# A change to a kernel

A Trainium2 kernel in raw Bass. Each change is traced through the code before it is run; then its result is given, and at the end why.

## The inputs

From the reference program:

~~~python
D_MODEL = 1024
BATCH = 1
SEQ = 256
DEPTH = 1
ATT_Q_HEADS = 8
ATT_KV_HEADS = 2
ATT_HEAD_DIM = 64
WINDOW = 128
ATT_BLOCK = 128
GLA_HEADS = 4
GLA_DK = 64
GLA_DV = 128
GLA_GATE_RANK = 16
GLA_GATE_NORMALIZER = 16.0
GLA_CHUNK = 64
N_EXPERTS = 32
TOP_K = 4
D_EXPERT = 1024
SWIGLU_LIMIT = 7.0
SWIGLU_ALPHA = 1.702
MOE_BLOCK = 128
NORM_EPS = 1e-6
ATT_WIDTH = ATT_Q_HEADS * ATT_HEAD_DIM
ATT_KV_WIDTH = ATT_KV_HEADS * ATT_HEAD_DIM
GLA_K_WIDTH = GLA_HEADS * GLA_DK
GLA_V_WIDTH = GLA_HEADS * GLA_DV
MIX_WIDTH = ATT_WIDTH + GLA_V_WIDTH
IN_SPLITS = (ATT_WIDTH, ATT_KV_WIDTH, ATT_KV_WIDTH, GLA_K_WIDTH, GLA_K_WIDTH, GLA_V_WIDTH, GLA_V_WIDTH, GLA_GATE_RANK)
IN_WIDTH = 2 * ATT_WIDTH + 2 * ATT_KV_WIDTH + 2 * GLA_K_WIDTH + 2 * GLA_V_WIDTH + GLA_GATE_RANK - ATT_WIDTH
HEAD_DIM = 64
D_MIX = D_MODEL
RG_WIDTH = 3 * D_MIX // 8
HG_WIDTH = 3 * D_MIX // 8
SC_WIDTH = D_MIX - RG_WIDTH - HG_WIDTH
RG_HEADS = RG_WIDTH // HEAD_DIM
HG_HEADS = HG_WIDTH // HEAD_DIM
def setup_inputs(seed=0):
    out = dict(first_inputs(seed))
    for name, value in second_inputs(seed + 1).items():
        if name != "x":
            out[name + "_2"] = value
    for name, value in third_inputs(seed + 2).items():
        if name != "x":
            out[name + "_3"] = value
    return out
def setup_inputs(seed=0):
    import zlib
    import numpy as np
    out = dict(_drawn_inputs(seed))
    spreads = {}
    factors = {'rg_b_r_2': 8.0, 'rg_b_i_2': 5.813}
    for name, (base, spread) in spreads.items():
        noise = np.random.default_rng([zlib.crc32(name.encode()), seed]).standard_normal(out[name].shape)
        drawn = base * np.exp(spread * noise) if base else spread * noise
        out[name] = __import__('jax').numpy.asarray(drawn.astype(out[name].dtype))
    for name, factor in factors.items():
        out[name] = (out[name] * factor).astype(out[name].dtype)
    return out
~~~

## The kernel

This version passes the check below. Parts that the changes do not touch are left out, as marked.

~~~python
from contextlib import ExitStack
import numpy as np
import concourse.bass as bass
from concourse import mybir
F32 = mybir.dt.float32
F32R = mybir.dt.float32r
I32 = mybir.dt.int32
ALU = mybir.AluOpType
ACT = mybir.ActivationFunctionType
AX = mybir.AxisListType
MUL, ADD, SUB, MAX, MIN = ALU.mult, ALU.add, ALU.subtract, ALU.max, ALU.min
T = 256
# ... lines 13 to 18 left out
NE = 32
# ... lines 20 to 27 left out
EPS = 1e-6
# ... lines 29 to 117 left out
class Plan:
    def __init__(self, nc, ctx, A, out):
# ... lines 120 to 122 left out
        self.ps = [ctx.enter_context(nc.psum_tensor(f"bank{i}", [128, 512], F32)) for i in range(8)]
# ... lines 124 to 134 left out
    def cc(self, name):
        tile, a, n = CONST_COLS[name]
        return self.t[tile][:, a:a + n]
# ... lines 138 to 142 left out
        self.drains, self.held, self.before, self.of = {}, {}, {}, {}
# ... lines 144 to 150 left out
    def up(self, name, *key, frees=None, by=1):
        sem = self.sem(name)
        c = self.counts[name]
        c.n += by
        if key:
            if key in c.value:
                raise ValueError(f"{name} {key} twice")
            c.value[key] = c.n
        if frees is not None:
            self.drains[frees] = (name, c.n)
        return sem, by
    def at(self, name, *key):
        sem = self.sem(name)
        if not key:
            return sem, self.counts[name].n
        known = self.counts[name].known
        return sem, (1 if known is None else known[key])
    def total(self, name):
        return self.sem(name), self.counts[name].total
    def mark(self, name, *key):
        self.sem(name)
        self.counts[name].value[key] = self.counts[name].n
    def mm(self, *key):
        return self.at("mm_done", *key)
    def act(self, *key):
        return self.at("act_done", *key)
    def dve(self, *key):
        return self.at("dve_done", *key)
    def pool(self, *key):
        return self.at("pool_done", *key)
    def MM(self, *key):
        return self.up("mm_done", *key)
    def ACT(self, *key, frees=None):
        return self.up("act_done", *key, frees=frees)
    def DVE(self, *key, frees=None):
        return self.up("dve_done", *key, frees=frees)
    def POOL(self, *key):
        return self.up("pool_done", *key)
    def bank(self, e, *key, hold=False):
        b = self.rotation.pop(0)
        if not hold:
            self.rotation.append(b)
        old, self.held[b] = self.held.get(b), key
        self.of[key] = b
        if old is not None and self.known_drain is not None:
            name, value = self.known_drain[old]
            e.wait_ge(self.sem(name), value)
        return self.ps[b]
    def release(self, *key):
        self.rotation.append(self.of[key])
    def got(self, *key):
        return self.ps[self.of[key]]
# ... lines 203 to 245 left out
def met(k, e, *name, of=("mm_done", "unit_done", "act_done", "dve_done", "pool_done")):
    for flag in of:
        e.wait_ge(*k.at(flag, "meet", *name))
def meet(k, e, own, *name):
    for flag in own:
        k.mark(flag, "meet", *name)
    met(k, e, *name)
PE_, ACT_, DVE_, POOL_ = ("mm_done", "unit_done"), ("act_done",), ("dve_done",), ("pool_done",)
# ... lines 254 to 303 left out
def unit_mm(k, e, bank, u, xhi, xlo, tok=(), parts=None):
# ... lines 305 to 326 left out
def quarters():
    return [(b, h) for b in range(2) for h in range(2)]
def quarter(a, b, h):
    return a[:, b, h * 512:(h + 1) * 512]
# ... lines 331 to 333 left out
        for i, bank in enumerate(banks):
# ... lines 335 to 341 left out
def upper_act(k, e, nm, gain, bias, hi, n=KC, key="hi", frees=False):
    for c in range(n):
# ... lines 344 to 346 left out
        inc = k.ACT(nm, key, c, frees=(nm, "turn", c // 2) if frees else None)
# ... lines 348 to 353 left out
def value_dve(k, e, nm, gain, bias, c, *key):
    x, src = k.t["x"][:, c, :], k.got(nm, "turn", c // 2)[:, c % 2 * 256:(c % 2 + 1) * 256]
    inc = k.DVE(*key, frees=(nm, "turn", c // 2))
# ... lines 357 to 374 left out
    mv = k.t["moments"]
    e.wait_ge(*k.dve(nm, "var", b))
    e.activation(mv[:, b, 1:2], mv[:, b, 1:2], ACT.Sqrt).then_inc(*k.ACT(nm, "std", b))
def square_dve(k, e, nm, b):
    q = k.t["quart"]
    e.wait_ge(*k.act(nm, "sq", b, 1))
    e.wait_ge(*k.dve())
    e.scalar_tensor_tensor(k.t["moments"][:, b, 1:2], q[:, 2 * b:2 * b + 1], EPS, q[:, 2 * b + 1:2 * b + 2], ADD, ADD).then_inc(*k.DVE(nm, "var", b))
def inverse_dve(k, e, nm, b):
    mv = k.t["moments"]
    e.wait_ge(*k.act(nm, "std", b))
    e.reciprocal(mv[:, b, 1:2], mv[:, b, 1:2]).then_inc(*k.DVE(nm, "shift", b))
# ... lines 387 to 389 left out
def rms_squares_act(k, e, nm, each):
    t = k.t
    for b in range(2):
        for h in range(2):
            e.wait_ge(*each(b, h))
            squares_act(k, e, nm, quarter(t["xa"], b, h), b, h, quarter(t["unit"], b, h))
        root_act(k, e, nm, b)
def rms_unit_dve(k, e, nm, b):
    t, mv = k.t, k.t["moments"]
    inverse_dve(k, e, nm, b)
    e.wait_ge(*k.dve())
    for h in range(2):
        e.tensor_scalar(quarter(t["unit"], b, h), quarter(t["xa"], b, h), mv[:, b, 1:2], None, MUL).then_inc(*k.DVE(nm, "unit", b, h))
def rms_dve(k, e, nm, add=None):
# ... lines 404 to 412 left out
def chain_act(k, e, nm, src, done, then):
    e.activation(k.t["warm"], k.cc("ident")[:, 0:1], ACT.Sqrt).then_inc(*k.ACT())
    for b in range(2):
        for h in range(2):
            e.wait_ge(*done(b, h))
            squares_act(k, e, nm, src(b, h), b, h, quarter(k.t["scrap"], b, h))
        root_act(k, e, nm, b)
    k.mark("act_done", "meet", nm)
    rms_squares_act(k, e, then, lambda b, h: k.dve(nm, "x", b, h))
    met(k, e, nm)
def chain_dve(k, e, nm, src, row, then, frees=None):
    t, mv = k.t, k.t["moments"]
    def scaled(b, h):
        if frees:
            e.wait_ge(*k.act(nm, "sq", b, h))
        e.tensor_tensor(quarter(t["unit"], b, h), src(b, h), row[:, h * 512:(h + 1) * 512], MUL).then_inc(*k.DVE(frees=frees and frees(b, h)))
    def add(b):
        inverse_dve(k, e, nm, b)
        e.wait_ge(*k.dve())
        for h in range(2):
            e.scalar_tensor_tensor(quarter(t["xa"], b, h), quarter(t["unit"], b, h), mv[:, b, 1:2], quarter(t["xa"], b, h), MUL, ADD).then_inc(*k.DVE(nm, "x", b, h))
    for h in range(2):
        scaled(0, h)
    if not frees:
        scaled(1, 0)
    square_dve(k, e, nm, 0)
    add(0)
    if frees:
        scaled(1, 0)
    scaled(1, 1)
    square_dve(k, e, nm, 1)
    add(1)
    meet(k, e, DVE_, nm)
    square_dve(k, e, then, 0)
    rms_unit_dve(k, e, then, 0)
    square_dve(k, e, then, 1)
    rms_unit_dve(k, e, then, 1)
# ... lines 450 to 482 left out
def acc_free(k, nm):
    for b in range(2):
        for h in range(2):
            k.release(nm, "acc", b, h)
# ... lines 487 to 535 left out
    bank = k.bank(e, nm)
# ... lines 537 to 555 left out
        bank = k.bank(e, nm, c)
# ... lines 557 to 604 left out
    e.tensor_tensor_scan(k.t[f"{nm}P{r}"], k.cc(f"r{r}")[:, 0:n * 256], flat(g), 0.0, MUL, ADD).then_inc(*k.DVE(nm, "sums", r))
# ... lines 606 to 623 left out
        key = (nm, "score", li, c, par)
        out, bank = D[:, par, c:c + w, :, :].rearrange("p c b s -> p (c b) s"), k.got(*key)[:, 0:w * 256].rearrange("p (b s) -> p b s", s=128)
# ... lines 626 to 637 left out
        key = (nm, "score", 8, c, par)
# ... lines 639 to 678 left out
    one = [("b_ada", 6 * DM)] + [(n, DM) for n in ("g_pre_mix", "g_post_mix", "g_pre_ffn", "g_post_ffn")] \
# ... lines 680 to 688 left out
def lay_params(k, g, names, early, ctx):
    rows, where = 0, []
# ... lines 691 to 723 left out
def params_dve(k, e, g):
    PT, PR, _ = k.plist[g]
# ... lines 726 to 774 left out
    bank = k.bank(e, "ada", i)
# ... lines 776 to 783 left out
    row = k.t[f"row{i % 2}"]
    if i in ROW_TILES:
        bank = k.bank(e, "gate", i)
# ... lines 787 to 824 left out
    bank = k.bank(e, "gate", i)
    e.wait_ge(*k.act("ada", i))
    e.matmul(bank[:, :], k.t["pick"], late_row(k, i)).then_inc(*k.MM("flip", i))
def late_gate_pool(k, e):
    g, bias, gain = k.t["g2"], k.t["unit"][:, 1, :], k.t["g1"]
    e.wait_ge(*k.mm("pre2", "turn", 3))
    for out, row in ((bias, k.A["b_ada"][0][5 * DM:6 * DM]), (gain, k.A["g_post_ffn"][0])):
# ... lines 832 to 836 left out
    e.tensor_tensor(g, g, gain, MUL).then_inc(*k.POOL("g2", "done"))
# ... lines 838 to 895 left out
    bank = k.bank(e, "b1T")
# ... lines 897 to 901 left out
    bank = k.bank(e, "late params")
    for g in (1, 2):
        e.wait_ge(*k.total(f"params{g}"))
        for i, rows in enumerate(k.plist[g][1]):
            t = e.transpose(bank[:, (2 * g - 2 + i) * 128:(2 * g - 1 + i) * 128], rows, k.cc("ident"))
    t.then_inc(*k.MM("late params"))
def turned_dve(k, e):
# ... lines 909 to 911 left out
    for g in (1, 2):
        inc = k.DVE("params", g, frees=("late params",) if g == 2 else None)
# ... lines 914 to 920 left out
def in_unit_act(k, e, n):
# ... lines 922 to 925 left out
    bank = k.got("w_in", n)
    inc = k.ACT("in", n, frees=None if g in (2, 7, 8) else ("w_in", n))
# ... lines 928 to 952 left out
def keys_dve(k, e):
    e.wait_ge(*k.act("v"))
    bank = k.got("w_in", 5)
    for half in range(2):
        src = bank[64 - half * 64:128 - half * 64, 0:256]
        inc = k.DVE("keys", frees=("w_in", 5)) if half else k.DVE()
# ... lines 959 to 970 left out
    bank = k.bank(e, "gla", "gate")
# ... lines 972 to 1074 left out
def gla_keep_dve(k, e, l):
    S = k.t["S"]
# ... lines 1077 to 1079 left out
    for c in range(2):
        e.wait_ge(*k.mm("gla", "score", l, c))
        for par in range(2):
            key = ("gla", "score", l, c, par)
            bank, h = k.got(*key), 2 * c + par
            inc = k.DVE("gla", "keep", l, c, par, frees=key)
# ... lines 1086 to 1096 left out
        bank = k.bank(e, "gla", "out", h0)
# ... lines 1098 to 1211 left out
def gate_rows_act(k, e, sem, at, gain):
    for i, row in enumerate((k.A["b_ada"][0][at:at + DM], k.A[gain][0])):
        e.dma_start(k.t["scrap"][:, i, :], row.partition_broadcast(128)).then_inc(*k.up(sem, by=16))
def row_gate_dve(k, e, n, sem, last):
    g, rows = k.t[n], k.t["scrap"]
    e.wait_ge(*k.total(sem))
    e.wait_ge(*k.act("grow", last))
    e.tensor_tensor(g, g, rows[:, 0, :], ADD).then_inc(*k.DVE())
    e.wait_ge(*k.dve())
    e.tensor_tensor(g, g, rows[:, 1, :], MUL).then_inc(*k.DVE(n, "done"))
# ... lines 1222 to 1231 left out
def swa_scores_pe(k, e, x):
# ... lines 1233 to 1238 left out
        g, cc = gs[a // 2], a % 2
# ... lines 1240 to 1243 left out
    for par in range(2):
        e.matmul(banks[par][:, :].rearrange("p (a k) -> p a k", k=nk), t["swaident"], over(t["swamask"][:, 256 - nk:256], w),
                 start=False, stop=True, skip_group_check=True).then_inc(*k.MM("swa", "s", x, par))
# ... lines 1247 to 1256 left out
def swa_exp_act(k, e, x):
# ... lines 1258 to 1261 left out
    for i in range(2 * w):
        par, a = divmod(i, w)
        inc = k.ACT(frees=("swa", "s", x, par)) if a == w - 1 else k.ACT()
        e.activation(t[f"sap{x % 2}"][:, i * nk:(i + 1) * nk], k.got("swa", "s", x, par)[:, a * nk:(a + 1) * nk], ACT.Exp,
                     bias=t[f"smx{x}"][:, i:i + 1], accum_out=t[f"ssm{x}"][:, i:i + 1]).then_inc(*inc)
# ... lines 1267 to 1275 left out
def swa_diag_pool(k, e, x):
    w = 2 * swa_shape(x)[3]
    e.wait_ge(*k.dve("swa", "r", x))
    e.tensor_tensor(k.t[f"sdg{x}"], over(k.cc("ident"), w), along(k.t[f"ssm{x}"][:, 0:w], 128), MUL).then_inc(*k.POOL("swa", "d", x))
# ... lines 1280 to 1283 left out
        bank = k.bank(e, "swa", "t", x, par)
# ... lines 1285 to 1302 left out
    bank = k.bank(e, "swa", "pv", x)
# ... lines 1304 to 1327 left out
    acc = acc_banks(k, e, "w_out")
# ... lines 1329 to 1413 left out
    sb("S", 128, 4, 3, 128), sb("og", 128, 4, 256)
# ... lines 1415 to 1439 left out
GROUPS = [(p, s) for p in range(NE) for s in range(2 if p in WIDE else 1)]
# ... lines 1441 to 1443 left out
OF = [[n for n, (q, _) in enumerate(GROUPS) if q == p] for p in range(NE)]
def route_pe(k, e):
    t = k.t
    bank = k.bank(e, "logits4")
# ... lines 1448 to 1457 left out
    bank = k.bank(e, "logits")
# ... lines 1459 to 1464 left out
    bank, tri, one = k.bank(e, "places"), k.cc("tri"), t["one1"]
# ... lines 1466 to 1485 left out
    t, one = k.t, k.t["one1"]
    perm = t["perm"][0:NE, :]
    if c == 0:
        bank = k.bank(e, "gT")
# ... lines 1490 to 1498 left out
        bank = k.bank(e, "perm")
# ... lines 1500 to 1502 left out
def bias2_pe(k, e):
    t = k.t
    for b, hf in quarters():
        e.matmul(k.bank(e, "b2", b, hf)[:, :], t["gT"][:, b * 128:(b + 1) * 128], t["b2"][:, hf * 512:(hf + 1) * 512]).then_inc(*k.MM("b2", b, hf))
def bias2_dve(k, e):
    e.wait_ge(*k.dve())
    for b, hf in quarters():
        av = quarter(k.t["acc"], b, hf)
        e.wait_ge(*k.mm("b2", b, hf))
        e.tensor_tensor(av, k.got("b2", b, hf)[:, :], av, ADD).then_inc(*k.DVE(frees=("b2", b, hf)))
# ... lines 1513 to 1527 left out
def route_dve(k, e):
    t = k.t
    L, mask, gates, st = t["L"], t["mask2"][:, :, 0:NE], t["gates"], t["st"]
# ... lines 1531 to 1550 left out
    bank = k.got("places")
# ... lines 1552 to 1559 left out
    both = slice(0, 2 * NE)
    e.tensor_copy(t["cnt"], bank[:, 2 * NE:3 * NE]).then_inc(*k.DVE())
    e.scalar_tensor_tensor(t["keys"], bank[both, 2 * NE:3 * NE], 32.0, k.cc("keyrow")[both, :], MUL, ADD).then_inc(*k.DVE())
    e.scalar_tensor_tensor(st[both, 8:9], bank[both, 3 * NE:3 * NE + 1], 32.0, k.cc("keycol")[both, :], MUL, ADD).then_inc(*k.DVE(frees=("places",)))
    e.wait_ge(*k.dve())
    e.tensor_scalar(t["keys"], t["keys"], st[both, 8:9], None, ALU.is_gt).then_inc(*k.DVE())
    e.wait_ge(*k.dve())
    e.tensor_reduce(st[both, 9:10], t["keys"], AX.X, ADD).then_inc(*k.DVE())
    e.wait_ge(*k.dve())
    e.tensor_scalar(t["perm"], k.cc("ranks")[both, :], st[both, 9:10], None, ALU.is_equal).then_inc(*k.DVE("perm"))
# ... lines 1570 to 1572 left out
    e.tensor_reduce(st[:, 2:4], gates, AX.X, ADD).then_inc(*k.DVE())
    e.wait_ge(*k.dve())
    e.reciprocal(st[:, 2:4], st[:, 2:4]).then_inc(*k.DVE())
# ... lines 1576 to 1578 left out
    e.tensor_tensor(gates, gates, along(st[:, 2:4], NE), MUL).then_inc(*k.DVE("gates"))
    one = slice(0, NE)
    e.tensor_tensor(t["keys"][one, :], t["perm"][one, :], k.cc("capof")[one, :], MUL).then_inc(*k.DVE())
    e.wait_ge(*k.dve())
    e.tensor_reduce(st[one, 10:11], t["keys"][one, :], AX.X, ADD).then_inc(*k.DVE())
    e.wait_ge(*k.dve())
    e.tensor_scalar(t["caps"], k.cc("ident")[one, one], st[one, 10:11], None, MUL).then_inc(*k.DVE("caps"))
    e.wait_ge(*k.mm("perm"))
    bank = k.got("perm")[:, :].rearrange("p (i e) -> p i e", i=16)
# ... lines 1588 to 1593 left out
    e.tensor_reduce(st[:, 4:5], t["cnt"], AX.X, MAX).then_inc(*k.DVE())
    e.wait_ge(*k.dve())
    e.tensor_scalar(t["count"], st[:, 4:5], -0.5, 0.0, ADD, MAX).then_inc(*k.DVE("count"))
def mark_dve(k, e, n):
    t, (p, s) = k.t, GROUPS[n]
    if n >= 3:
        e.wait_ge(*k.mm("G", n - 3))
# ... lines 1601 to 1613 left out
    bank = k.bank(e, "xs", n)
# ... lines 1615 to 1627 left out
    bank = k.bank(e, "xg", n)
# ... lines 1629 to 1632 left out
def select_g_pe(k, e, n):
    bank = k.bank(e, "G", n)
# ... lines 1635 to 1637 left out
    m.then_inc(*k.MM("G", n))
# ... lines 1639 to 1648 left out
def select_g_act(k, e, n):
    if n >= 5:
        e.wait_ge(*k.mm("scatter", n - 5))
    e.wait_ge(*k.mm("G", n))
    e.activation(k.t[f"G{n % 5}"], k.got("G", n)[:, 0:256], ACT.Copy).then_inc(*k.ACT("G", n, frees=("G", n)))
# ... lines 1654 to 1657 left out
def up_pe(k, e, p, c, banks):
    t, m = k.t, k.up_load(p, c // 2)
    if c == 0:
        e.wait_ge(*k.act("xg", OF[p][-1]))
# ... lines 1662 to 1676 left out
def bias_pe(k, e, p, banks):
    t = k.t
    for n in OF[p]:
        if SLIM[n]:
            for q in range(4):
                rows = slice(q % 2 * NE, (q % 2 + 1) * NE)
# ... lines 1683 to 1685 left out
        for j in range(2):
            rows = slice(j * NE, (j + 1) * NE)
# ... lines 1688 to 1699 left out
        bank = k.got("up", n, j)
        e.tensor_scalar(t[f"sx{j}"], bank[:, 0:512:2], 7.0, None, MIN).then_inc(*k.DVE("gate", "x", n, j))
        e.tensor_scalar(a[:, j * 256:(j + 1) * 256], bank[:, 1:512:2], 7.0, -7.0, MIN, MAX).then_inc(*k.DVE(frees=("up", n, j)))
# ... lines 1703 to 1710 left out
        before = [m for m in range(n) if UPS[m] > j]
# ... lines 1712 to 1715 left out
def turn_a_pe(k, e, n):
    bank = k.bank(e, "aT", n)
    e.wait_ge(*k.dve("gate", n))
    for c in range(2 if SLIM[n] else 4):
        a = k.t[f"ab{n % 3}"][:, c * 128:(c + 1) * 128] if SLIM[n] else k.t[f"ab{n % 3}"][:, c:512:4]
        i = e.transpose(bank[:, c * 128:(c + 1) * 128], a, k.cc("ident"))
# ... lines 1722 to 1727 left out
def down_pe(k, e, p, half, banks):
    m = k.down_load(p, half)
    if half == 0:
        e.wait_ge(*k.act("aT", OF[p][-1]))
    W = k.expert_slot(m).rearrange("p (r n) -> p r n", r=4)
    e.wait_ge(*k.expert_landed(m))
    for n in OF[p]:
        for r in range(4):
            if SLIM[n]:
                a = k.t[f"aT{n % 3}"][:, half, r * 32:(r + 1) * 32]
                for h in range(4):
                    q = e.matmul(banks[n][h * 32:(h + 1) * 32, 0:256], a, W[:, r, h * 256:(h + 1) * 256], start=half + r == 0, stop=half + r == 4, skip_group_check=True)
                continue
            a = k.t[f"aT{n % 3}"][:, r, half * CAP:(half + 1) * CAP]
            for h in range(2):
                q = e.matmul(banks[n][h * CAP:(h + 1) * CAP, :], a, W[:, r, h * 512:(h + 1) * 512], start=half + r == 0, stop=half + r == 4, skip_group_check=True)
    q.then_inc(*k.up("expert_used"))
def down_act(k, e, n):
# ... lines 1746 to 1748 left out
    e.activation(k.t[f"Y{n % 3}"][:, 0:COLS[n]], k.got("down", n)[:, 0:COLS[n]], ACT.Copy).then_inc(*k.ACT("Y", n, frees=("down", n)))
def scatter_pe(k, e, n):
    t = k.t
    e.wait_ge(*k.act("Y", n))
    if SLIM[n]:
        for q in range(4):
            bank, rows = k.bank(e, "back", n, q), slice(q * 32, (q + 1) * 32)
            for b in range(2):
                i = e.matmul(bank[:, b * 256:(b + 1) * 256], t[f"G{n % 5}"][rows, b * 128:(b + 1) * 128], t[f"Y{n % 3}"][rows, 0:256])
            i.then_inc(*k.MM("back", n, q))
        k.mark("mm_done", "scatter", n)
        return
    for b in range(2):
        for h in range(2):
            bank, half = k.bank(e, "back", n, b, h), slice(h * CAP, (h + 1) * CAP)
            e.matmul(bank[:, :], t[f"G{n % 5}"][half, b * 128:(b + 1) * 128], t[f"Y{n % 3}"][half, :]).then_inc(*k.MM("back", n, b, h))
    k.mark("mm_done", "scatter", n)
def scatter_dve(k, e, n, *key):
    e.wait_ge(*k.dve())
    if SLIM[n]:
        for q in range(4):
# ... lines 1770 to 1778 stand in the diff
            av, bank = k.t["acc"][:, b, h * 512:(h + 1) * 512], k.got("back", n, b, h)[:, :]
            e.wait_ge(*k.mm("back", n, b, h))
            if n == 0:
# ... lines 1782 to 1787 stand in the diff
        if p < NE:
            ups = {n: [k.bank(e, "up", n, j, hold=True) for j in range(UPS[n])] for n in OF[p]}
        for c in range(KC):
            if p < NE:
                up_pe(k, e, p, c, ups)
            if p == 0:
                route_rest_pe(k, e, c)
            if p == LATE_AT and c == 5:
                turned_pe(k, e)
                for i in LATE:
# ... lines 1798 to 1800 left out
            if c == 1 and p >= 1:
                for n in OF[p - 1]:
                    turn_a_pe(k, e, n)
            elif c == 3 and p >= 2:
                for n in OF[p - 2]:
                    scatter_pe(k, e, n)
            elif c == 4 and p + 1 < NE:
                for n in OF[p + 1]:
                    select_x_pe(k, e, n)
                for n in OF[p + 1] + (OF[0] if p == 0 else []):
                    select_g_pe(k, e, n)
            elif c == 6 and p + 1 < NE:
                for n in OF[p + 1]:
                    turn_x_pe(k, e, n)
        if p < NE:
            bias_pe(k, e, p, ups)
# ... lines 1817 to 1822 stand in the diff
        if p < NE:
            for n in OF[p]:
# ... lines 1825 to 1832 stand in the diff
def experts_act(k, e):
    for p in range(NE + 1):
        if p >= 1:
            for n in OF[p - 1]:
                turn_a_act(k, e, n)
        if p + 1 < NE:
            for n in OF[p + 1]:
                select_x_act(k, e, n)
            for n in OF[p + 1] + (OF[0] if p == 0 else []):
                select_g_act(k, e, n)
# ... lines 1843 to 1845 left out
            for n in OF[p + 1]:
                turn_x_act(k, e, n)
        if p < NE:
            for n in OF[p]:
# ... lines 1850 to 1852 left out
        if p >= 1:
            for n in OF[p - 1]:
                down_act(k, e, n)
    k.mark("act_done", "meet", "experts")
    return over_count(k, e)
def experts_dve(k, e):
    e.wait_ge(*k.dve())
    for n in OF[0]:
        mark_dve(k, e, n)
    for p in range(NE + 1):
        if p + 1 < NE:
            for n in OF[p + 1]:
# ... lines 1865 to 1871 stand in the diff
            bias2_dve(k, e)
        if p < NE:
            for n in OF[p]:
# ... lines 1875 to 1881 stand in the diff
    if s < NSLOT // 2:
        for j in range(k.last_load - NSLOT, k.last_load):
            if j % NSLOT // 2 == s:
                _, _, _, flag, key = k.loads[j]
                e.wait_ge(*(k.lo_at(key) if flag == "lo_done" else k.at(flag, *key)))
        return
    halves = [(2 * s - NSLOT + i) % NP for i in range(2)]
    e.wait_ge(*k.used(max(u for u in range(k.last_dense + 1) if u % NP in halves)))
def experts_sp(k, e):
    expert = [0] * NE
# ... lines 1892 to 1917 left out
def overflow_sp(k, e):
# ... lines 1919 to 1921 left out
    e.wait_ge(*k.expert_free(NE * 6 - 1))
    with e.If(e.value_load(t["count"][0:1, 0:1], min_val=0, max_val=T) >= 1):
        for x in range(NE):
            W1, W2 = wview(k.A["w_mlp1"][0, x]), wview(k.A["w_mlp2"][0, x])
            for h in range(4):
                if x or h:
                    e.wait_ge(*(k.at("slow_mm_done", x, "up", h - 1) if h else k.at("slow_mm_done", x - 1, "down", 1)))
                e.dma_start(wt, W1[:, :, h * 512:(h + 1) * 512]).then_inc(*k.up("slow_in", x, "up", h, by=16))
            for hf in range(2):
                e.wait_ge(*(k.at("slow_mm_done", x, "down", 0) if hf else k.at("slow_mm_done", x, "up", 3)))
# ... lines 1932 to 1940 stand in the diff
        met(k, e, "experts")
        for x in range(NE):
            for h in range(4):
                e.wait_ge(*k.at("slow_in", x, "up", h))
                for j in range(2):
                    bank = ps[j]
                    if h:
                        e.wait_ge(*k.at("slow_dve_done", x, h - 1, j))
                    elif x:
                        e.wait_ge(*k.at("slow_dve_done", x - 1, "down", 1, 1))
# ... lines 1951 to 1955 left out
                k.mark("slow_mm_done", x, "up", h)
            e.wait_ge(*k.at("slow_dve_done", x, 3, 1))
            for hf in range(2):
                e.wait_ge(*k.at("slow_in", x, "down", hf))
                for b in range(2):
                    if hf:
                        e.wait_ge(*k.at("slow_dve_done", x, "down", 0, b))
                    for c in range(KC):
                        m = e.matmul(ps[2 + b][:, :], act[:, c, b * 128:(b + 1) * 128], wt[:, c, :], start=c == 0, stop=c == KC - 1)
                    m.then_inc(*k.up("slow_mm_done", x, "down", hf, b))
                k.mark("slow_mm_done", x, "down", hf)
        e.wait_ge(*k.at("slow_dve_done", NE - 1, "down", 1, 1))
def overflow_act(k, e, past):
    t = k.t
    with e.If(past >= 1):
        met(k, e, "experts")
        for x in range(NE):
            for h in range(4):
                for j in range(2):
# ... lines 1975 to 1981 stand in the diff
    with e.If(past >= 1):
        met(k, e, "experts")
        gov = t["gov"]
        e.tensor_tensor(gov, t["posm"], over(t["caprow"], 2), ALU.is_gt).then_inc(*k.up("slow_dve_done"))
        e.wait_ge(*k.at("slow_dve_done"))
        e.tensor_tensor(gov, gov, t["gates"], MUL).then_inc(*k.up("slow_dve_done"))
        e.wait_ge(*k.at("slow_dve_done"))
        e.tensor_scalar(gov, gov, 0.5, None, MUL).then_inc(*k.up("slow_dve_done"))
        for x in range(NE):
            for h in range(4):
                for j in range(2):
                    bank, c, out = ps[j], 4 * h + 2 * j, t["s_act"][:, 2 * h + j, :]
                    e.wait_ge(*k.at("slow_mm_done", x, h, j))
                    if h + j == 0 and x:
                        e.wait_ge(*k.at("slow_mm_done", x - 1, "down", 1))
                    e.wait_ge(*k.at("slow_dve_done"))
                    e.tensor_tensor(t["s_x"], bank[:, 0:256], b1T[:, c:c + 1, x].to_broadcast([128, 256]), ADD).then_inc(*k.up("slow_dve_done"))
                    e.tensor_tensor(out, bank[:, 256:512], b1T[:, c + 1:c + 2, x].to_broadcast([128, 256]), ADD).then_inc(*k.up("slow_dve_done"))
                    e.wait_ge(*k.at("slow_dve_done"))
                    e.tensor_scalar(t["s_x"], t["s_x"], 7.0, None, MIN).then_inc(*k.up("slow_dve_done", x, h, j, "x"))
                    e.tensor_scalar(out, out, 7.0, -7.0, MIN, MAX).then_inc(*k.up("slow_dve_done"))
                    e.wait_ge(*k.at("slow_act_done", x, h, j))
                    e.wait_ge(*k.at("slow_dve_done"))
                    e.scalar_tensor_tensor(t["s_x"], t["s_th"], 1.0, t["s_x"], ADD, MUL).then_inc(*k.up("slow_dve_done"))
                    e.wait_ge(*k.at("slow_dve_done"))
# ... lines 2007 to 2067 stand in the diff
    k.border("overflow")
    k.wide = k.t["expert"][:, NSLOT // 2, :].rearrange("p (k n) -> p k n", k=KC)
    with ExitStack() as ci:
        bi = lambda name, *sh: k.sb(name, sh, F32, ci)
        bi("htok", 128, 2, DM)
        bi("mask2", 128, 2, 2 * NE)
        for n in ("L", "gates", "posm", "gov", "gatp", "posp"):
            bi(n, 128, 2, NE)
        bi("st", 128, 16), bi("gT", NE, 512), bi("cnt", 128, NE), bi("caprow", 128, NE)
        bi("keys", 2 * NE, NE), bi("perm", 2 * NE, NE), bi("caps", NE, NE)
        k.sb("idx", [1, NE], I32, ci)
        for i in range(3):
            bi(f"P{i}", 128, 2, CAP), bi(f"Pg{i}", 128, 2, 128), bi(f"aT{i}", 128, 4, 128)
            bi(f"xg{i}", 128, KC, CAP)
        for i in range(2):
            k.t[f"xs{i}"] = flat(k.t["unit"])[:, i * 512:(i + 1) * 512]
        bi("best", 128, 2, 8), bi("whichf", 128, 2, 8), k.sb("which", [128, 2, 8], mybir.dt.uint32, ci)
        for i in range(5):
            bi(f"G{i}", 128, 256)
        for i in range(2):
            bi(f"sx{i}", 128, 256), bi(f"sh{i}", 128, 256)
        share = bi("share", 128, 3072)
        k.t["parts"] = share[:, 0:256]
# ... lines 2091 to 2099 stand in the diff
MIX_ORDER = (0, 3, 1, 2)
HEADS_A, HEADS_B = (0, 1, 6, 7), (2, 3, 4, 5)
def z_unit_pe(k, e, n):
    t, g = k.t, Z_ORDER[n]
    unit_mm(k, e, k.bank(e, "w_in_2", n), k.first["w_in_2"] + n, t["a2_hi"], t["a2_lo"], [j for j in range(2) if 2 * g + j in Z_TOK])
def z_unit_act(k, e, n):
    u = k.first["w_in_2"] + n
    split_act(k, e, u + 3)
    e.wait_ge(*k.used(u))
    e.activation(flat(pair(k.t["z"], Z_ORDER[n])), k.got("w_in_2", n)[:, :], ACT.Copy).then_inc(*k.ACT("z", n, frees=("w_in_2", n)))
# ... lines 2110 to 2124 left out
def heads2_act(k, e, nm, rt):
    e.wait_ge(*k.mm(nm))
    e.activation(rt, k.got(nm)[:, 0:256], ACT.Sqrt, bias=k.t["hg_sm"][:, 9:10]).then_inc(*k.ACT(nm, "rt", frees=(nm,)))
def rows_half_pe(k, e, acc, u, xhi, xlo, b, first):
# ... lines 2129 to 2133 left out
    for c in range(2):
        for w, x in ((hi, xhi), (hi, xlo), (lo, xhi)):
            for h in range(2):
                m = e.matmul(acc[b, h][:, :], x[:, c, b * 128:(b + 1) * 128], w[:, c, h * 512:(h + 1) * 512], start=fresh, stop=False, skip_group_check=True)
# ... lines 2138 to 2140 left out
def block2_pe(k, e):
    t = k.t
    turn_rows_pe(k, e, "mix2", done=k.dve)
    first_units_pe(k, e, [k.bank(e, "w_in_2", n) for n in range(2)], k.first["w_in_2"], ((), ()), "mix2", t["a2_hi"], t["a2_lo"])
# ... lines 2145 to 2147 left out
    acc, u = acc_banks(k, e, "w_out_2"), k.first["w_out_2"]
# ... lines 2149 to 2155 left out
        bank = k.bank(e, "hg", "out", c)
# ... lines 2157 to 2198 left out
def block2_act(k, e):
# ... lines 2200 to 2215 left out
    e.wait_ge(*k.dve("mix2", "lo", 3))
# ... lines 2217 to 2224 left out
    for c in range(3):
        e.activation(t["u"][:, c, :], t["z"][:, c, :], ACT.Identity, bias=cb[:, c:c + 1], scale=cw[:, 9 + c:10 + c]).then_inc(*k.ACT("rg", "tap", c))
# ... lines 2227 to 2251 left out
def between_act(k, e, li):
# ... lines 2253 to 2264 left out
    if li == 1:
# ... lines 2266 to 2271 left out
        for c in range(3):
            half = sm[:, 21 + c:22 + c]
            e.activation(t["a"][:, c, :], t["r"][:, c, :], ACT.Exp, bias=half, scale=half).then_inc(*k.ACT())
        e.wait_ge(*k.act())
        for c in range(3):
            half = sm[:, 21 + c:22 + c]
            e.activation(t["r"][:, c, :], t["r"][:, c, :], ACT.Tanh, bias=half, scale=half).then_inc(*k.ACT())
        e.activation(t["rb2"], t["a"], ACT.Square).then_inc(*k.ACT("rg", "t"))
    elif li == 2:
        e.wait_ge(*k.dve("rg", "b2"))
        e.activation(t["rb2"], t["rb2"], ACT.Sqrt, scale=-1.0).then_inc(*k.ACT("rg", "beta"))
# ... lines 2283 to 2286 left out
def small2_dve(k, e):
# ... lines 2288 to 2290 left out
    e.memset(sm[:, 9:10], EPS).then_inc(*k.DVE())
# ... lines 2292 to 2405 left out
    nlam, e1, zz, z2, acc = [sm[:, 3 * i:3 * i + 3] for i in range(5)]
# ... lines 2407 to 2430 left out
def add_sums_dve(k, e, nm, done, sums):
    def add(b, h):
        xa = quarter(k.t["xa"], b, h)
        e.wait_ge(*done(b, h))
        e.tensor_tensor(xa, k.got(sums, "acc", b, h)[:, :], xa, ADD).then_inc(*k.DVE(nm, "x", b, h, frees=(sums, "acc", b, h)))
# ... lines 2436 to 2438 left out
    acc = acc_banks(k, e, "ple_proj")
# ... lines 2440 to 2456 left out
    acc = acc_banks(k, e, "ple_gate")
# ... lines 2458 to 2463 left out
def conv_ffn_act(k, e):
# ... lines 2465 to 2468 left out
    for b, h in quarters():
        e.wait_ge(*done(b, h))
        e.activation(quarter(t["pp"], b, h), k.got("ple_proj", "acc", b, h)[:, :], ACT.Copy, scale=0.5).then_inc(*k.ACT("pp", b, h, frees=("ple_proj", "acc", b, h)))
# ... lines 2472 to 2498 left out
    for b, h in quarters():
# ... lines 2500 to 2503 left out
        e.activation(quarter(t["unit"], b, h), k.got("ple_gate", "acc", b, h)[:, :], ACT.Tanh, scale=0.5).then_inc(*k.ACT("ple", "tanh", b, h, frees=("ple_gate", "acc", b, h)))
    k.mark("act_done", "meet", "fin2")
    e.activation(t["warm"], k.cc("ident")[:, 0:1], ACT.Sqrt).then_inc(*k.ACT())
# ... lines 2507 to 2513 left out
def conv_ffn_dve(k, e):
# ... lines 2515 to 2540 left out
    add = add_sums_dve(k, e, "ple", done, "cf")
# ... lines 2542 to 2546 left out
    xa, unit = t["xa"], t["unit"]
    def gated(b, h):
        e.wait_ge(*k.act("ple", "tanh", b, h))
        e.wait_ge(*k.act("pp", b, h))
        e.scalar_tensor_tensor(quarter(unit, b, h), quarter(unit, b, h), 1.0, quarter(t["pp"], b, h), ADD, MUL).then_inc(*k.DVE())
        e.wait_ge(*k.dve())
        e.tensor_tensor(quarter(xa, b, h), quarter(xa, b, h), quarter(unit, b, h), ADD).then_inc(*k.DVE("fin2", "x", b, h))
# ... lines 2554 to 2608 left out
def norm_act(k, e, nm, ln, u):
    t, mv = k.t, k.t["moments"]
    gain, bias = k.V[ln + "_g_3"], k.V[ln + "_b_3"]
    def std(b):
        e.wait_ge(*k.dve(nm, "var", b))
        e.activation(mv[:, b, 1:2], mv[:, b, 1:2], ACT.Sqrt, bias=t["quart"][:, 0:1]).then_inc(*k.ACT(nm, "std", b))
    e.activation(t["warm"], k.cc("ident")[:, 0:1], ACT.Sqrt).then_inc(*k.ACT())
    std(0)
    e.wait_ge(*k.dve(nm, "shift", 0))
    for h in range(2):
        cols = slice(h * 512, (h + 1) * 512)
        e.activation(t["unit"][:, 0, cols], t["xa"][:, 0, cols], ACT.Identity, bias=mv[:, 0, 2:3], scale=mv[:, 0, 1:2]).then_inc(*k.ACT(nm, "unit", 0, h))
# ... lines 2621 to 2623 left out
def sums_dve(k, e, nm, u, scale, b, h):
    t, cols = k.t, slice(h * 512, (h + 1) * 512)
    xa = t["xa"][:, b, cols]
    e.wait_ge(*(k.used(u) if b + h == 2 else k.mm(nm, "acc", b, h)))
    e.scalar_tensor_tensor(xa, k.got(nm, "acc", b, h)[:, :], scale, xa, MUL, ADD).then_inc(*k.DVE(frees=(nm, "acc", b, h)))
    e.wait_ge(*k.dve())
    e.bn_stats(t["stats"][:, b, h, :], xa).then_inc(*k.DVE())
def mean_dve(k, e, nm, b):
    t, mv = k.t, k.t["moments"]
    e.wait_ge(*k.dve())
    e.bn_aggr(mv[:, b, 0:2], t["stats"][:, b, :, :].rearrange("p a b -> p (a b)")).then_inc(*k.DVE(nm, "var", b))
def rstd_dve(k, e, nm, b):
    mv = k.t["moments"]
    e.wait_ge(*k.act(nm, "std", b))
    e.reciprocal(mv[:, b, 1:2], mv[:, b, 1:2]).then_inc(*k.DVE(nm, "rstd", b))
def shift_dve(k, e, nm, b):
    mv = k.t["moments"]
    e.wait_ge(*k.dve())
    e.scalar_tensor_tensor(mv[:, b, 2:3], mv[:, b, 0:1], -1.0, mv[:, b, 1:2], MUL, MUL).then_inc(*k.DVE(nm, "shift", b))
def norm_dve(k, e, nm, ln, u, scale):
    t, mv = k.t, k.t["moments"]
    gain, bias = k.V[ln + "_g_3"], k.V[ln + "_b_3"]
# ... lines 2646 to 2656 left out
    for h in range(2):
        cols = slice(h * 512, (h + 1) * 512)
        e.tensor_scalar(t["unit"][:, 1, cols], t["xa"][:, 1, cols], mv[:, 1, 0:1], mv[:, 1, 1:2], SUB, MUL).then_inc(*k.DVE(nm, "unit", 1, h))
    lower_dve(k, e, nm, gain, bias, t["x_hi"], t["x_lo"])
def last_norm_act(k, e, nm):
    t, mv = k.t, k.t["moments"]
# ... lines 2663 to 2669 left out
def last_norm_pool(k, e, nm):
    t = k.t
    unit, rows = t["unit"][:, 0, 512:], t["rows"]
# ... lines 2673 to 2678 left out
    t, mv = k.t, k.t["moments"]
    def centre(b, h):
        e.scalar_tensor_tensor(quarter(t["unit"], b, h), quarter(t["xa"], b, h), mv[:, b, 0:1], t["rows"][:, 0, h * 512:(h + 1) * 512], SUB, MUL).then_inc(*k.DVE())
    def finish(b, h):
        e.scalar_tensor_tensor(quarter(t["unit"], b, h), quarter(t["unit"], b, h), mv[:, b, 1:2], t["rows"][:, 1, h * 512:(h + 1) * 512], MUL, ADD).then_inc(*k.DVE("out", b, h))
# ... lines 2684 to 2714 left out
    e.tensor_scalar(k.t["rows"], k.t["rows"], ALPHA, None, MUL).then_inc(*k.POOL())
# ... lines 2716 to 2720 left out
        e.tensor_tensor(t["xa"][:, b, :], t["unit"][:, b, :], t["rows"][:, 0, :], MUL).then_inc(*k.POOL())
        e.wait_ge(*k.pool())
        e.tensor_tensor(t["xa"][:, b, :], t["xa"][:, b, :], t["rows"][:, 1, :], ADD).then_inc(*(k.POOL(nm, "x") if b else k.POOL()))
# ... lines 2724 to 2779 left out
    e.tensor_scalar(t["rows"][:, 0, :], t["rows"][:, 0, :], ALPHA, None, MUL).then_inc(*k.POOL())
# ... lines 2781 to 2784 left out
        e.tensor_tensor(t["xa"][:, b, :], t["unit"][:, b, :], t["rows"][:, 0, :], MUL).then_inc(*(k.POOL("l0_ffn1", "x") if b else k.POOL()))
# ... lines 2786 to 2809 left out
        bank = k.bank(e, "gm", "mix", i)
# ... lines 2811 to 2821 left out
    acc = acc_banks(k, e, "gm")
# ... lines 2823 to 2839 left out
    t, mv = k.t, k.t["mv"]
# ... lines 2841 to 2864 left out
        e.activation(v, v, ACT.Identity, bias=mv[:, 0, 2:3], scale=mv[:, 0, 1:2]).then_inc(*k.ACT("gm", "unit", i))
# ... lines 2866 to 2883 left out
    v, mv = t["gv3"], t["mv"]
# ... lines 2885 to 2913 left out
        o, u, bank = t[f"tmp{i % 2}"], t[f"gel{i % 4}"], k.got("gm", "mix", i)
# ... lines 2915 to 2934 left out
def gmlp_pool(k, e):
# ... lines 2936 to 2942 left out
    for ch in range(24):
        for a, n, g in gm_groups(ch):
            e.wait_ge(*k.pool())
            e.tensor_scalar(t["mbias"][a:a + n, ch, :], t["wsum"][a:a + n, g, :], k.V["l0_gm_ln_b_3"][a:a + n, ch:ch + 1], None, MUL).then_inc(*k.POOL())
            e.wait_ge(*k.pool())
            e.tensor_tensor(t["mbias"][a:a + n, ch, :], t["mbias"][a:a + n, ch, :], t["gbs"][a:a + n, g, :], ADD).then_inc(*k.POOL())
# ... lines 2949 to 3003 left out
def nsa_in_act(k, e):
# ... lines 3005 to 3011 left out
        bank = k.got("nsa", g)
# ... lines 3013 to 3032 left out
    e.activation(t["identr"], k.cc("ident"), ACT.Copy).then_inc(*k.ACT())
# ... lines 3034 to 3069 left out
        for hf in range(2):
# ... lines 3071 to 3076 left out
def hidden_pe(k, e, nm):
    t, bank = k.t, k.bank(e, "cmp", nm, "parts")
    e.wait_ge(*k.at("hidden_in", nm))
# ... lines 3080 to 3085 left out
def hidden_part_act(k, e, nm):
# ... lines 3087 to 3091 left out
    for par in range(2):
        rows = slice(64 * par, 64 * par + 60)
        inc = k.ACT("cmp", nm, "parts", frees=("cmp", nm, "parts")) if par else k.ACT()
        e.activation(k.t["hpart"][rows, :], k.got("cmp", nm, "parts")[rows, 0:256], ACT.Copy).then_inc(*inc)
# ... lines 3096 to 3098 left out
        bank = k.bank(e, "cmp", nm, h)
# ... lines 3100 to 3111 left out
    t, bank = k.t, k.bank(e, "cmp", "k", "out")
# ... lines 3113 to 3123 left out
def compressed_k_dve(k, e):
# ... lines 3125 to 3130 left out
    for par in range(2):
        rows = slice(64 * par, 64 * par + 64)
        e.tensor_tensor(t["kbd"][rows, :, par * 15:(par + 1) * 15], t["kcm"][rows, :].rearrange("p (g n) -> p g n", g=4),
                        t["rot"][rows, :].rearrange("p (g n) -> p g n", g=4), ADD).then_inc(*(k.DVE("cmp", "k") if par else k.DVE()))
def compressed_v_pe(k, e):
    t, bank = k.t, k.bank(e, "cmp", "v", "out")
# ... lines 3137 to 3142 left out
    bank = k.got("cmp", "v", "out")[0:60, 0:256].rearrange("p (g d) -> p g d", g=4)
# ... lines 3144 to 3150 left out
    bank = k.bank(e, "short", n)
# ... lines 3152 to 3155 left out
    bank = k.bank(e, "nsa", "gates")
# ... lines 3157 to 3160 left out
def short_dve(k, e, n, step):
    t = k.t
    p, st = t[f"sp{n}"], t[f"sst{n}"]
# ... lines 3164 to 3187 left out
    bank = k.bank(e, "short", "turn", n)
# ... lines 3189 to 3195 left out
def job_scores_pe(k, e, x):
# ... lines 3197 to 3199 left out
    for cc in range(2):
# ... lines 3201 to 3205 left out
    for par in range(2):
        late = banks[par][:, :].rearrange("p (a k) -> p a k", k=nk)[:, :, n * 128:nk]
        e.matmul(late, t["identr"], over(t["maskr"], 512 // nk), start=False, stop=True, skip_group_check=True).then_inc(*k.MM("att", "s", x, par))
# ... lines 3209 to 3215 left out
def job_exp_act(k, e, x):
# ... lines 3217 to 3220 left out
    for par in range(2):
        e.wait_ge(*k.dve("att", "max", x, par))
        for a in range(w):
            i = par * w + a
            e.activation(t[f"ap{x % 3}"][:, i * nk:(i + 1) * nk], k.got("att", "s", x, par)[:, a * nk:(a + 1) * nk], ACT.Exp,
                         bias=t[f"amx{x % 4}"][:, i:i + 1], accum_out=t[f"asm{x % 4}"][:, i:i + 1]) \
# ... lines 3227 to 3243 left out
def job_weight_pool(k, e, x):
    e.wait_ge(*k.dve("att", "r", x))
    p, r = job_weighted(k, x, 1)
    e.tensor_tensor(p, p, r, MUL).then_inc(*k.POOL("att", "w", x, 1))
# ... lines 3248 to 3250 left out
        bank = k.bank(e, "att", "t", x, par)
# ... lines 3252 to 3270 left out
        bank = k.bank(e, "att", "o", n, g, hold=True)
# ... lines 3272 to 3490 left out
    ffn3_dve(k, e, "l0_ffn2")
    norm_dve(k, e, "l0_ffn2", "l0_ln3", last["l0_ffn2"], 0.5)
    ffn3_dve(k, e, "l1_ffn1")
    norm_dve(k, e, "l1_ffn1", "l1_ln1", last["l1_ffn1"], 0.5)
    nsa_in_dve(k, e)
    nsa_dve(k, e)
    ffn3_dve(k, e, "l1_ffn2")
    last_norm_dve(k, e, "l1_ffn2", last["l1_ffn2"], 0.5)
def program_pool(k, e):
    start_pool(k, e)
# ... lines 3501 to 3507 stand in the diff
    decay_less_pool(k, e, "hg", 3)
    for n in ("mix2", "fin2"):
        meet(k, e, POOL_, n)
    first_residual_pool(k, e)
    gmlp_pool(k, e)
    meet(k, e, POOL_, "gm")
    residual_pool(k, e, "l0_ffn2", "gm")
    scaled_rows_pool(k, e, "l0_ln3")
    residual_pool(k, e, "l1_ffn1", "l0_ffn2")
    scaled_rows_pool(k, e, "l1_ln1")
    residual_pool(k, e, "nsa", "l1_ffn1")
    e.wait_ge(*k.dve("l1_ffn1", "lo", 3))
    e.memset(k.t["kbd"], 0.0).then_inc(*k.POOL())
    for par in range(2):
        rows = slice(64 * par, 64 * par + 64)
        e.wait_ge(*k.pool())
        e.tensor_copy(k.t["fold60"][rows, :], k.cc("ident")[rows, 64 * par:64 * par + 60]).then_inc(*k.POOL())
    e.wait_ge(*k.pool())
    e.memset(k.t["hpart"], 0.0).then_inc(*k.POOL("cmp", "zero"))
    meet(k, e, POOL_, "nsa_in")
# ... lines 3528 to 3587 left out
~~~

## The check

Each version is built for the chip and then run in the instruction-level simulator with its race detector on. The run must end, and the outputs must be finite and agree with the reference within bounds. A version can fail by a data race, a semaphore race, a deadlock, NaN or inf, wrong values, a read of memory that it has not written, or a refusal by the build. The simulator fills memory that was never written with NaN and refuses most reads of bytes that still belong to an earlier tile.

## Change 1, to the kernel above

~~~diff
--- before.py
+++ after.py
@@ -1770,9 +1770,6 @@
             av = k.t["acc"][:, :, q * 256:(q + 1) * 256]
             e.wait_ge(*k.mm("back", n, q))
             e.tensor_tensor(av, two(k.got("back", n, q)[:, :]), av, ADD).then_inc(*k.DVE(frees=("back", n, q)))
-            if key and q % 2:
-                for b in range(2):
-                    k.mark("dve_done", *key, b, q // 2)
         return
     for b in range(2):
         for h in range(2):
@@ -1782,6 +1779,24 @@
                 e.tensor_copy(av, bank).then_inc(*k.DVE(frees=("back", n, b, h)))
             else:
                 e.tensor_tensor(av, bank, av, ADD).then_inc(*k.DVE(*((*key, b, h) if key else ()), frees=("back", n, b, h)))
+def sums_begin_pe(k, e):
+    for b, h in quarters():
+        bank = k.bank(e, "sum", "acc", b, h, hold=True)
+        e.wait_ge(*k.dve("acc", b, h))
+        e.matmul(bank[:, :], k.cc("ident"), quarter(k.t["acc"], b, h), start=True, stop=False, skip_group_check=True)
+def sums_end_pe(k, e):
+    t, n = k.t, OF[NE - 1][0]
+    e.wait_ge(*k.act("Y", n))
+    for side in range(2):
+        if side:
+            e.wait_ge(*k.mm("sum", "left", 1, 1))
+        for b, h in quarters():
+            rows = slice((2 * h + side) * 32, (2 * h + side + 1) * 32)
+            e.matmul(k.got("sum", "acc", b, h)[:, side * 256:(side + 1) * 256], t[f"G{n % 5}"][rows, b * 128:(b + 1) * 128], t[f"Y{n % 3}"][rows, 0:256],
+                     start=False, stop=True, skip_group_check=True).then_inc(*k.MM("sum", "acc" if side else "left", b, h))
+    acc_free(k, "sum")
+def sum_bank(k, b, h):
+    return k.got("sum", "acc", b, h)[:, :]
 SMALL_AT = 18
 def experts_pe(k, e):
     for p in range(NE + 1):
@@ -1817,6 +1832,8 @@
         if p >= 1:
             downs = {n: k.bank(e, "down", n, hold=True) for n in OF[p - 1]}
             for i in range(2):
+                if i and p == NE:
+                    sums_begin_pe(k, e)
                 down_pe(k, e, p - 1, i, downs)
             for n in OF[p - 1]:
                 k.release("down", n)
@@ -1825,8 +1842,7 @@
                 for j in range(UPS[n]):
                     k.release("up", n, j)
     past = over_count(k, e)
-    for n in OF[NE - 1]:
-        scatter_pe(k, e, n)
+    sums_end_pe(k, e)
     for flag in PE_:
         k.mark(flag, "meet", "experts")
     return past
@@ -1865,7 +1881,7 @@
                 mark_dve(k, e, n)
         if p >= 2:
             for n in OF[p - 2]:
-                scatter_dve(k, e, n)
+                scatter_dve(k, e, n, *(("acc",) if p == NE else ()))
         if p == LATE_AT:
             turned_dve(k, e)
         if p == B2_AT:
@@ -1875,7 +1891,6 @@
                 gate_dve(k, e, n)
         if p == SMALL_AT:
             small2_dve(k, e)
-    e.memset(k.t["moments"][:, :, 2:3], EPS).then_inc(*k.DVE())
     k.mark("dve_done", "meet", "experts")
     return over_count(k, e)
 def dense_left(k, e, s):
@@ -1932,9 +1947,8 @@
                 e.dma_start(wt, W2[:, :, hf * 512:(hf + 1) * 512]).then_inc(*k.up("slow_in", x, "down", hf, by=16))
         e.wait_ge(*k.at("slow_mm_done", NE - 1, "down", 1))
 def over_banks(k):
-    n = OF[NE - 1][0]
-    back = {k.of["back", n, q] for q in range(4)}
-    return [k.ps[i] for i in range(8) if i not in back]
+    sums = {k.of["sum", "acc", b, h] for b, h in quarters()}
+    return [k.ps[i] for i in range(8) if i not in sums]
 def overflow_pe(k, e, past):
     t, wt, act, ps = k.t, k.wide, k.t["s_act"], over_banks(k)
     with e.If(past >= 1):
@@ -1975,7 +1989,6 @@
                     e.wait_ge(*k.at("slow_dve_done", x, h, j, "x"))
                     e.activation(t["s_th"], t["s_x"], ACT.Tanh, scale=0.851).then_inc(*k.up("slow_act_done", x, h, j))
         e.wait_ge(*k.at("slow_dve_done", NE - 1, "down", 1, 1))
-    met(k, e, "experts", of=PE_)
     k.past("act", "overflow")
 def overflow_dve(k, e, past):
     t, b1T, ps = k.t, k.t["b1T"], over_banks(k)
@@ -2007,61 +2020,21 @@
                     e.scalar_tensor_tensor(out, out, 1.0, t["s_x"], ADD, MUL).then_inc(*k.up("slow_dve_done", x, h, j))
             for hf in range(2):
                 for b in range(2):
-                    av = t["acc"][:, b, hf * 512:(hf + 1) * 512]
+                    av = sum_bank(k, b, hf)
                     e.wait_ge(*k.at("slow_mm_done", x, "down", hf, b))
-                    e.scalar_tensor_tensor(av, ps[2 + b][:, :], t["gov"][:, b, x:x + 1], av, MUL, ADD).then_inc(*k.up("slow_dve_done", x, "down", hf, b))
+                    e.wait_ge(*k.at("slow_dve_done"))
+                    e.tensor_scalar(t["s_out"], ps[2 + b][:, :], t["gov"][:, b, x:x + 1], None, MUL).then_inc(*k.up("slow_dve_done"))
+                    e.wait_ge(*k.at("slow_dve_done"))
+                    e.tensor_tensor(av, av, t["s_out"], ADD).then_inc(*k.up("slow_dve_done", x, "down", hf, b))
         e.wait_ge(*k.at("slow_dve_done", NE - 1, "down", 1, 1))
-    met(k, e, "experts", of=PE_)
     k.past("dve", "overflow")
 def moe_out_act(k, e):
-    t, mv = k.t, k.t["moments"]
-    e.activation(t["warm"], k.cc("ident")[:, 0:1], ACT.Sqrt).then_inc(*k.ACT())
-    for b in range(2):
-        e.wait_ge(*k.dve("post2", "var", b))
-        e.activation(mv[:, b, 1:2], mv[:, b, 1:2], ACT.Sqrt, bias=mv[:, b, 2:3]).then_inc(*k.ACT("post2", "std", b))
-    k.mark("act_done", "meet", "post2")
-    rms_squares_act(k, e, "mix2", lambda b, h: k.dve("post2", "x", b, h))
-    met(k, e, "post2")
-def moe_scaled(k, e, b, h, inc):
-    e.tensor_tensor(quarter(k.t["unit"], b, h), quarter(k.t["acc"], b, h), k.t["g2"][:, h * 512:(h + 1) * 512], MUL).then_inc(*inc)
-def moe_out_pool(k, e):
+    chain_act(k, e, "post2", lambda b, h: sum_bank(k, b, h), lambda b, h: k.mm("sum", "acc", b, h), "mix2")
     met(k, e, "experts", of=PE_)
-    for h in range(2):
-        e.wait_ge(*k.dve("acc", 1, h))
-        moe_scaled(k, e, 1, h, k.POOL("post2", "scaled", h))
 def moe_out_dve(k, e):
-    t, mv, acc, st = k.t, k.t["moments"], k.t["acc"], k.t["post2_stats"]
-    def stats(b, h):
-        e.bn_stats(st[:, b, h, :], quarter(acc, b, h)).then_inc(*k.DVE())
-    def mean_square(b):
-        e.wait_ge(*k.dve())
-        e.bn_aggr(mv[:, b, 0:2], st[:, b, :, :].rearrange("p a b -> p (a b)")).then_inc(*k.DVE())
-        e.wait_ge(*k.dve())
-        e.scalar_tensor_tensor(mv[:, b, 1:2], mv[:, b, 0:1], mv[:, b, 0:1], mv[:, b, 1:2], MUL, ADD).then_inc(*k.DVE("post2", "var", b))
-    def add(b):
-        inverse_dve(k, e, "post2", b)
-        e.wait_ge(*k.dve())
-        for h in range(2):
-            if b:
-                e.wait_ge(*k.pool("post2", "scaled", h))
-            e.scalar_tensor_tensor(quarter(t["xa"], b, h), quarter(t["unit"], b, h), mv[:, b, 1:2], quarter(t["xa"], b, h), MUL, ADD).then_inc(*k.DVE("post2", "x", b, h))
-    for n in OF[NE - 1]:
-        scatter_dve(k, e, n, "acc")
-    e.wait_ge(*k.dve())
-    for b in range(2):
-        for h in range(2):
-            stats(b, h)
-        mean_square(b)
     e.wait_ge(*k.pool("g2", "done"))
-    for h in range(2):
-        moe_scaled(k, e, 0, h, k.DVE())
-    for b in range(2):
-        add(b)
-    meet(k, e, DVE_, "post2")
-    square_dve(k, e, "mix2", 0)
-    rms_unit_dve(k, e, "mix2", 0)
-    square_dve(k, e, "mix2", 1)
-    rms_unit_dve(k, e, "mix2", 1)
+    chain_dve(k, e, "post2", lambda b, h: sum_bank(k, b, h), k.t["g2"], "mix2", lambda b, h: ("sum", "acc", b, h))
+    met(k, e, "experts", of=PE_)
 def lay_moe(k, c):
     k.sb("acc", [128, 2, DM], F32, c)
     k.last_dense, k.last_load = len(k.units) - 1, len(k.loads)
@@ -2091,9 +2064,8 @@
         k.t["hits"] = share[:, 256:512].rearrange("p (b j e) -> p b j e", b=2, j=4)
         for i in range(3):
             k.t[f"ab{i}"], k.t[f"Y{i}"] = share[:, i * 1024:i * 1024 + 512], share[:, i * 1024 + 512:(i + 1) * 1024]
-        bi("post2_stats", 128, 2, 2, 6)
         k.t["s_act"] = share[:, 0:2048].rearrange("p (a b) -> p a b", a=KC)
-        k.t["s_x"], k.t["s_th"] = share[:, 2048:2304], share[:, 2304:2560]
+        k.t["s_x"], k.t["s_th"], k.t["s_out"] = share[:, 2048:2304], share[:, 2304:2560], share[:, 2560:3072]
 RG = (("rg_w_r_2", "BD0", "r", 15), ("rg_w_i_2", "BD1", "ig", 18))
 Z_ORDER = (4, 5, 3, 0, 1, 2, 9, 10, 11, 8, 7, 6)
 Z_TOK = (12, 13, 14)
@@ -3501,7 +3473,6 @@
     meet(k, e, POOL_, "post1")
     late_gate_pool(k, e)
     meet(k, e, POOL_, "experts")
-    moe_out_pool(k, e)
     meet(k, e, POOL_, "post2")
     e.wait_ge(*k.dve("mix2", "unit", 1, 1))
     decay_pool(k, e, "hg", k.t["hD"])
~~~

### Trace

1. Hunks in order.
   - `scatter_dve`: the slim branch no longer marks `("acc", b, h)`. The full branch keeps its keyed increments.
   - New `sums_begin_pe`, `sums_end_pe` and `sum_bank`: four held PSUM banks `("sum","acc",b,h)`, reading `acc`, `G` and `Y`.
   - `experts_pe`: `sums_begin_pe` goes between the two down halves at p = 32. `sums_end_pe` replaces the last scatter.
   - `experts_dve`: key `"acc"` is passed at p = 32. The EPS memset of `moments[:, :, 2:3]` goes.
   - `over_banks`: excludes the sum banks.
   - Overflow: the trailing `met(..., of=PE_)` lines go. The DVE adds into a sum bank through `s_out`.
   - `moe_out_act` and `moe_out_dve`: rebuilt on `chain_act` and `chain_dve`. `moe_out_pool` and `moe_scaled` go.
   - `lay_moe`: `post2_stats` goes and `s_out = share[:, 2560:3072]` comes.

2. Are the new banks legal and free? At p = 32 no `up` bank is taken. Tracing the PE: `aT` takes one bank at c = 1, the scatter of OF[30] takes its banks at c = 3, `down` takes one with `hold=True`, and then four sums are held. With `down` popped, seven banks rotate. The sums pop four and leave three. Each pop runs `e.wait_ge(self.sem(name), value)` on the old occupant's drain. Old `back` banks are drained by the DVE's `frees=("back", ...)`, and `aT`, `up` or old `down` banks by earlier ACT and DVE work. The `down` bank held at p = 32 cannot be chosen because it left the list.

3. Does the early wait deadlock? `e.wait_ge(*k.dve("acc", b, h))` needs the DVE's `scatter_dve` of OF[30] at p = 32. That waits only on `mm("back", n, ...)`, issued by the PE at c = 3 of the same p, before the down halves. `turn_a_pe` at c = 1 waits on gate 31, which the DVE issues at p = 31. No edge returns to the second down half, so there is no cycle.

4. Does the key exist? The keyed increments now come only from the full branch: `k.DVE(*((*key, b, h) if key else ()), ...)`. If the group of rank 30 were slim, `known[key]` would be missing at build. If rank 30 had two groups, `up` would raise "twice". The lines defining `SLIM` and `WIDE` are left out, so neither case can be shown. With one full group the four keys appear once each, in quarter order. This stays an open dependency.

5. Is `acc` complete when it is copied? Each keyed add is the last scatter into its quarter apart from the last expert. `scatter_dve` opens with `e.wait_ge(*k.dve())`, and `bias2_dve` also adds to `acc` at `B2_AT`, whose value is unseen. Only `B2_AT` = 32 would put it after the keys.

6. The sums by hand. Begin: identity [128,128] against [128,512] fp32 fills one 2 KiB bank with `start=True`, which clears the bits over the bank and sets them for all columns written, as the Trainium skill's PSUM page states. End, bank (b=0, h=0), side 0: rows 0:32, columns 0:256. Side 1: rows 32:64, columns 256:512. For h = 1: rows 64:96 and 96:128. The old slim scatter mapped q to output columns q*256, and q = 2h + side is the same map. `start=False` therefore adds the last expert onto the copied `acc`, and every element receives exactly one slim term.

7. Do different row tiles meet in one bank? Bank (0,0) gets row tile 0 on side 0 and row tile 1 on side 1. The Trainium skill warns that two row tiles writing one bank at once collide. Before side 1 stands `e.wait_ge(*k.mm("sum", "left", 1, 1))`. Matmuls complete in program order, so that value means all four side-0 writes are finished. Side 0 against the full-array begin is separated by the wait on `act("Y", n)`: `Y` follows the second down half, which was issued after the begins. Within a side, tiles 0 and 2 (or 1 and 3) go to different banks.

8. Consumers. ACT waits on `done(b, h)` = `mm("sum","acc",b,h)`, the side-1 increment, so both column halves are there. Could ACT and DVE read one bank together? `chain_dve` is given `frees`, so `scaled` first does `e.wait_ge(*k.act(nm, "sq", b, h))`. That orders the DVE read behind ACT's read of that quarter and, through it, behind the PE. The DVE's increment frees the bank under the key `acc_free` released, so a later matmul waits for the last reader.

9. Operands. `scaled` multiplies a PSUM bank by `g2` in SBUF: one PSUM input. The overflow's `tensor_scalar` reads `ps[2 + b]` with a pointer scalar, and the following add has one PSUM input and writes fp32. Eight minus four sum banks leaves `ps[0..3]`, exactly those indexed. `s_out` lies over `Y2`; overflow begins after `met(k, e, "experts")`, which includes `mm_done` past `sums_end_pe`.

10. Chain order by hand. ACT squares (0,0) and (0,1), then waits for `var 0`. The DVE does scaled(0,0), scaled(0,1), var 0, then `add(0)` waits for `std 0`. ACT continues to (1,0), which releases `scaled(1,0)`. The `mix2` squares write `unit` only after `dve(nm, "x", b, h)`, whose instruction is the last reader of that quarter. No ring forms.

11. What left with the removed blocks? The EPS column served the old Sqrt with `bias=mv[:, b, 2:3]`. The chain adds EPS in `square_dve` as an immediate and the printed post2 path never reads column 2. The early PE wait on ACT and DVE is replaced per quarter by `mm("sum", ...)`, and the full one returns at the end of both functions. The Pool's work on `unit[:, 1, :]` for `g2` is ordered by the kept `pool("g2","done")`. Its `meet(k, e, POOL_, "experts")` already covers the PE flags, and the `post2` meeting is still marked by ACT and DVE.

12. `unit` also holds `xs0` and `xs1` in block 0. PE reads of them precede the sum matmuls in order, and the DVE writes only behind `sq`, hence behind `mm`. That overlap is closed.

13. `chain_act` writes `quarter(k.t["scrap"], b, h)`, which the old post2 path did not touch. Is `scrap` still its own memory during the MoE? Its allocation is left out. The chain's `frees=None` form suggests an SBUF source was once used with it, but that is no proof. Nothing printed shows another owner, so no fault follows.

14. Weighing. The accumulation, the row-tile wait, the bank drains and the cross-engine reads all close. The riskiest new access is the second row tile into each sum bank, closed by the wait on `mm("sum","left",1,1)`. The residue is the unseen shape of rank 30, the unseen value of `B2_AT` and the lifetime of `scrap`; none yields a fault from the printed lines. The forecast is a pass.

Verdict before the run: it passes the check (chance of passing: 72 in 100).

### Result

The version passed the check. It also gave the right result on a Trainium2 chip.

## Why change 1 passed

A near version failed with a data race:

~~~text
PsumBankConflict: PSUM bank conflict (core 0): PE WRITE(bank3) and the earlier PE WRITE(bank3) both use PSUM bank 3, partitions 0-31, and nothing orders them: the earlier instruction is PE instruction #3458 and engine PE is only synchronized with PE instructions through #3457. PSUM collision: two Tensor Engine matmuls from different row tiles (stationary operands at SBUF partitions 0 and 32, tiling mode 32x128) write the same PSUM bank quadrant (partitions 0-127 and 0-127) without ordering. The PE array runs different row tiles of one tiling mode concurrently; on trn2 this is NRT error 1004 (PSUM_COLLISION) at 4 or more fp32 columns per matmul and silently wrong sums at 1-2 columns.
[cut]
~~~

From that version to this one:

~~~diff
--- before.py
+++ after.py
@@ -1788,11 +1788,11 @@
     t, n = k.t, OF[NE - 1][0]
     e.wait_ge(*k.act("Y", n))
-    for b, h in quarters():
-        bank = k.got("sum", "acc", b, h)
-        for q in (2 * h, 2 * h + 1):
-            rows = slice(q * 32, (q + 1) * 32)
-            m = e.matmul(bank[:, q % 2 * 256:(q % 2 + 1) * 256], t[f"G{n % 5}"][rows, b * 128:(b + 1) * 128], t[f"Y{n % 3}"][rows, 0:256],
-                         start=False, stop=True, skip_group_check=True)
-        m.then_inc(*k.MM("sum", "acc", b, h))
+    for side in range(2):
+        if side:
+            e.wait_ge(*k.mm("sum", "left", 1, 1))
+        for b, h in quarters():
+            rows = slice((2 * h + side) * 32, (2 * h + side + 1) * 32)
+            e.matmul(k.got("sum", "acc", b, h)[:, side * 256:(side + 1) * 256], t[f"G{n % 5}"][rows, b * 128:(b + 1) * 128], t[f"Y{n % 3}"][rows, 0:256],
+                     start=False, stop=True, skip_group_check=True).then_inc(*k.MM("sum", "acc" if side else "left", b, h))
     acc_free(k, "sum")
 def sum_bank(k, b, h):
~~~

The place where this could most easily have broken is `sums_end_pe`. Each sum bank gets one 32-row product on columns 0:256 and another on 256:512, from different row tiles: rows 0:32 and 32:64 for h = 0, rows 64:96 and 96:128 for h = 1. Disjoint columns do not help. The Trainium skill's PSUM page says different row tiles may not access one bank at the same time, and that software must order them.

`e.wait_ge(*k.mm("sum", "left", 1, 1))` does this. It stands between side 0 and side 1 and waits for the completion of the last of four side-0 matmuls. Matmuls complete in program order, so the other three are finished too. Within a side, neighbouring matmuls go to different banks.

The near version issued `for q in (2 * h, 2 * h + 1)` back to back into one bank. Its message names two PE writes to bank3, with stationary operands at partitions 0 and 32 and tiling mode 32x128. That fits q = 0 and q = 1 at h = 0; b is not named. Queue order alone did not order them. The differing lines split the pair by side and add the wait. The present version passed the simulator and, separately, gave the right result on the chip.

The trace in hindsight. The forecast was right, and step 7 decided it: it names the row-tile pair and the wait that separates it. Step 3 has one false phrase: "That waits only on `mm("back", n, ...)`". `scatter_dve` also opens with `e.wait_ge(*k.dve())`, which covers earlier DVE work and adds no cycle. Step 4 rested on left-out lines; the build and pass show that the four `("acc", b, h)` keys exist once each. Step 5's unseen `B2_AT` and step 13's unseen `scrap` allocation did no harm in these runs. Step 7's claim that `Y` follows the second down half leans on left-out lines of `down_act`. Whether the overflow branch of step 9 was taken is not shown.

To carry over. When 32-row matmuls of one tiling mode accumulate into one PSUM bank quadrant, check that products from different row tiles have a completion wait or an explicit drain between them, even where their columns are disjoint and both sit on the PE queue.
